# A change to a kernel

A Trainium2 kernel in raw Bass. Each change is traced through the code before it is run; then its result is given, and at the end why.

## The inputs

From the reference program:

~~~python
D_MODEL = 1024
BATCH = 1
SEQ = 1024
DEPTH = 1
CHUNK = 64
N_META = 16
HEAD_DIM = 64
SB_HEADS = 8
SWA_HEADS = 8
SWA_KV_HEADS = 2
SWA_GROUP = SWA_HEADS // SWA_KV_HEADS
SB_WIDTH = SB_HEADS * HEAD_DIM
SWA_WIDTH = SWA_HEADS * HEAD_DIM
SWA_KV_WIDTH = SWA_KV_HEADS * HEAD_DIM
MIX_WIDTH = SB_WIDTH + SWA_WIDTH
IN_WIDTH = 3 * SB_WIDTH + SWA_WIDTH + 2 * SWA_KV_WIDTH
IN_SPLITS = (SB_WIDTH, 2 * SB_WIDTH, 3 * SB_WIDTH, 3 * SB_WIDTH + SWA_WIDTH,
             3 * SB_WIDTH + SWA_WIDTH + SWA_KV_WIDTH)
SB_BLOCK = 128
WINDOW = 128
WINDOW_CHUNKS = WINDOW // CHUNK
ROPE_THETA = 10000.0
PEER_HEADS = 8
PEER_N_KEYS = 128
PEER_N_EXPERTS = PEER_N_KEYS * PEER_N_KEYS
PEER_KEY_DIM = 128
PEER_HALF = PEER_KEY_DIM // 2
PEER_TOPK = 16
PEER_TOKEN_BLOCK = 128
RMS_EPS = 1e-6
kernel_name = 'hybrid_stickbreak_swa_sink_peer_block'
_drawn_inputs = setup_inputs
def setup_inputs(seed: int = 0) -> dict:
    key = jax.random.key(seed)
    ks = jax.random.split(key, 16)
    f32 = jnp.float32
    nrm = lambda k, shape, s: jax.random.normal(k, shape, f32) * s
    return {
        'x': nrm(ks[0], (BATCH, SEQ, D_MODEL), 1.0),
        'meta_tokens': nrm(ks[1], (N_META, D_MODEL), 1.0),
        'ln_mix': 1.0 + nrm(ks[2], (DEPTH, D_MODEL), 0.02),
        'w_in': nrm(ks[3], (DEPTH, D_MODEL, IN_WIDTH), D_MODEL ** -0.5),
        'sb_out_norm': 1.0 + nrm(ks[4], (DEPTH, SB_WIDTH), 0.02),
        'swa_out_norm': 1.0 + nrm(ks[5], (DEPTH, SWA_WIDTH), 0.02),
        'sinks': nrm(ks[6], (DEPTH, SWA_HEADS), 0.5),
        'w_out': nrm(ks[7], (DEPTH, MIX_WIDTH, D_MODEL), MIX_WIDTH ** -0.5),
        'ln_ffn': 1.0 + nrm(ks[8], (DEPTH, D_MODEL), 0.02),
        'peer_query': nrm(ks[9], (DEPTH, D_MODEL, PEER_HEADS * PEER_KEY_DIM), D_MODEL ** -0.5),
        'peer_sub_keys': nrm(ks[10], (DEPTH, PEER_HEADS, 2, PEER_N_KEYS, PEER_HALF), PEER_HALF ** -0.5),
        'expert_u': nrm(ks[11], (DEPTH, PEER_N_EXPERTS, D_MODEL), D_MODEL ** -0.5),
        'expert_v': nrm(ks[12], (DEPTH, PEER_N_EXPERTS, D_MODEL), 0.1),
        'final_norm': 1.0 + nrm(ks[13], (D_MODEL,), 0.02),
    }
def setup_inputs(seed=0):
    import zlib
    import numpy as np
    out = dict(_drawn_inputs(seed))
    spreads = {}
    factors = {'sb_out_norm': 17.387,
     'swa_out_norm': 16.875,
     'sinks': 8.0,
     'ln_ffn': 30.244,
     'final_norm': 7.559}
    for name, (base, spread) in spreads.items():
        noise = np.random.default_rng([zlib.crc32(name.encode()), seed]).standard_normal(out[name].shape)
        drawn = base * np.exp(spread * noise) if base else spread * noise
        out[name] = __import__('jax').numpy.asarray(drawn.astype(out[name].dtype))
    for name, factor in factors.items():
        out[name] = (out[name] * factor).astype(out[name].dtype)
    return out
~~~

## The kernel

This version passes the check below. Parts that the changes do not touch are left out, as marked.

~~~python
from contextlib import ExitStack
import numpy as np
import concourse.bass as bass
from concourse import mybir
F32 = mybir.dt.float32
U32 = mybir.dt.uint32
ALU = mybir.AluOpType
ACT = mybir.ActivationFunctionType
AX = mybir.AxisListType
P = 128
D = 1024
SEQ = 1024
META = 16
HD = 64
HEADS = 8
PAIRS = HEADS // 2
DC = D // P
NT = SEQ // P
L = SEQ + META
QKW = 3 * P
VW = HEADS * HD + P
# ... lines 22 to 27 left out
NKEYS = 128
NEXP = NKEYS * NKEYS
TOPK = 16
PH = 8
K = PH * TOPK
NEG = -1e30
NB = 9
GRP = 2
NG = K // GRP
HALF = P // GRP
SEGS = []
_at = 0
for _a0, _na in ((0, 1), (1, 1), (2, 1), (3, 1), (4, 1), (5, 3), (8, 8)):
    _nb = TOPK // (_a0 + 1)
# ... lines 42 to 47 stand in the diff
def extent(g, j):
    return (P if j < NT else META), (P if j == 2 * g + 1 else 0), (P if 2 * g <= j < NT else 0)
FIRST_UNITS = [(p, j) for c in (0, 2) for j in (1, 0, NT) for p in (c, c + 1)]
FIRST_AT = 11
LATE = {0: (1, group_units(1, 4)), 1: (2, group_units(2, 2)), 3: (3, group_units(3, 2))}
LATE_OF = (0, 1, 1, 3, 3)
LATE_STEP = {0: (3, 2), 1: (2, 1), 3: (3, 2)}
LATE_AT = {f: [28 + LATE_STEP[f][0] * u // LATE_STEP[f][1] for u in range(len(units))]
           for f, (g, units) in LATE.items()}
LOGS, SOFT, LATER = 2, 4, 4
# ... lines 58 to 68 left out
def out_base(b, first):
    return since(0, lambda f: LATE[f][1][-1][0] + 1, b, first)
# ... lines 71 to 77 left out
QA, KA, QB, VA, KV = range(5)
UNIT_KINDS = [(m, p) for p in range(PAIRS) for m in (QA, KA, VA)] + [(KV, 0), (KV, 1)] + [(QB, p) for p in range(PAIRS)]
FRONT_KINDS = [(QB, p) for p in range(PAIRS)] + [(KV, 0)] + [(m, p) for p in range(PAIRS) for m in (QA, KA)]
CHUNKS = ([(m, p, 0, 1) for m, p in FRONT_KINDS] + [(m, p, 1, 2) for m, p in UNIT_KINDS]
          + [(m, p, 2, 4) for m, p in UNIT_KINDS])
NF = len(FRONT_KINDS)
# ... lines 84 to 90 stand in the diff
K_PIECE = {p: i for i, (m, p, tb, c) in enumerate(PIECES) if m == KA and tb == 0}
CHUNK_END = {c: i for i, (m, p, tb, c) in enumerate(PIECES)}
CHUNK_START = {c: i for i, (m, p, tb, c) in reversed(list(enumerate(PIECES)))}
# ... lines 94 to 110 stand in the diff
    return sum(len(parts) for parts in PARTS[:t]) + i + 1
ONE_MORE, NARROW, WIDE = 42, 56, STREAM_BLOCKS * NG
RING = [8, 7, 0, 4, 5, 6, 2, 3]
SLOT, BEFORE, _free = [], [], list(RING)
# ... lines 115 to 123 left out
    BEFORE.append(max((at for at in range(max(0, _G - NB), _G) if SLOT[at] == SLOT[_G]), default=None))
# ... lines 125 to 127 left out
C_IOTA = 6 * P
# ... lines 129 to 133 left out
class Own:
    def __init__(self, engine, semaphore):
        self.engine, self.semaphore, self.n = engine, semaphore, 0
    def link(self, instruction):
        self.n += 1
        instruction.then_inc(self.semaphore, 1)
        self.engine.wait_ge(self.semaphore, self.n)
# ... lines 141 to 145 left out
def block_program(nc, x, meta, w_chunks, w_v, consts, rope_cs, w_out, sinks, ln_ffn, fnorm,
                  w_query, keys_t, experts, out):
    with ExitStack() as ctx:
        def sb(name, words):
            return ctx.enter_context(nc.sbuf_tensor(name, [P, words], F32))
        def sem(name):
            return ctx.enter_context(nc.semaphore(name))
        def scratch(name, shape):
            return nc.dram_tensor(name, shape, F32, kind="Internal").ap()
        def parts(region, sizes):
            at, views = 0, []
# ... lines 157 to 162 left out
        ps = ctx.enter_context(nc.psum_tensor("ps", [P, 8, 512], F32))
# ... lines 164 to 170 left out
        iota = cst[:, C_IOTA:C_IOTA + NC]
# ... lines 172 to 184 left out
        xn0, vall = grid(xn0_v, DC), grid(vall_v, 3)
# ... lines 186 to 213 left out
        pT = pT_v.rearrange("p (a h n) -> p a h n", a=2, h=8)
        s_all = grid(pT_v, 2 * PH)
        ssb = grid(ssb_v[:, 0:HEADS * WIN], HEADS)
        sq = grid(sq_v, 8)
        hnT = grid(sq_v, DC)
        half = TOPK // 2 * NC
        eq_pT, eq_ssb = (
            grid(view[:, 0:2 * step], 2)[:, :, 0:half].rearrange("p u (k n) -> p u k n", n=NC)
            for view, step in ((pT_v, PH * NKEYS), (ssb_v, half)))
        qT = grid(qT_v, PH)
        ob = grid(qT_v[:, 0:512], 4)
        qb_v, vown, oa_v = parts(in_v, [512, P, 512])
        qb = grid(qb_v, 4)
        oa = grid(oa_v, 4)
        topv, topf = grid(topv_v, 16), grid(topf_v, 16)
        topi = grid(topf_v.bitcast(U32), 16)
        cs, ci = grid(cs_v, PH), grid(ci_v, PH)
        tops, posf = grid(tops_v, PH), grid(posf_v, PH)
        pos = grid(posf_v.bitcast(U32), PH)
# ... lines 233 to 261 left out
        r2 = small[:, 44:46]
# ... lines 263 to 278 left out
        consts_in, side_in, wv_in = sem("consts_in"), sem("side_in"), sem("wv_in")
        fnb_in, gain_in = sem("fnb_in"), sem("gain_in")
        xs_out, xs_in = sem("xs_out"), sem("xs_in")
        x_in = [sem(f"x_in{i}") for i in range(NT + 1)]
        squared, scaled, turned, xT_ready = sem("squared"), sem("scaled"), sem("turned"), sem("xT_ready")
        v_summed, v_kept, zeroed = sem("v_summed"), sem("v_kept"), sem("zeroed")
        side_out, v_out, kf_out = sem("side_out"), sem("v_out"), sem("kf_out")
        chunk_in = [sem(f"chunk_in{i}") for i in range(NF + 2)]
        stage_out = [sem(f"stage_out{i}") for i in range(STB)]
        proj_summed, proj_kept, turn_done, rope_done = (
            sem("proj_summed"), sem("proj_kept"), sem("turn_done"), sem("rope_done"))
# ... lines 290 to 296 stand in the diff
            sem("lz_half"), sem("lz_ready"), sem("llog_ready"), sem("lsp_ready"), sem("ltri_done"),
            sem("lacc_ready"), sem("lw_ready"), sem("lw_used"))
        lo_ready, lo_out = sem("lo_ready"), [sem(f"lo_out{i}") for i in range(2)]
        wout_in, wq_in = sem("wout_in"), sem("wq_in")
        wout_scaled = sem("wout_scaled")
        tile_in, score_done, max_ready, exp_ready, p_ready = (
            sem("tile_in"), sem("score_done"), sem("max_ready"), sem("exp_ready"), sem("p_ready"))
        pt_done, pt_kept_a, pt_kept_v, ob_done, ob_ready, ssq_done, r2_ready = (
            sem("pt_done"), sem("pt_kept_a"), sem("pt_kept_v"), sem("ob_done"), sem("ob_ready"),
            sem("ssq_done"), sem("r2_ready"))
        mix_done, h2_ready, h2_squared, hn_ready = (
            sem("mix_done"), sem("h2_ready"), sem("h2_squared"), sem("hn_ready"))
        hnT_done, hnT_kept, qT_done, qT_kept, key_done, key_kept = (
            sem("hnT_done"), sem("hnT_kept"), sem("qT_done"), sem("qT_kept"), sem("key_done"),
            sem("key_kept"))
        oa_in, gate_in, gate_exp, routed = sem("oa_in"), sem("gate_in"), sem("gate_exp"), sem("routed")
        rows_in = [sem(f"rows_in{i}") for i in range(NB)]
        idx_ready, dotted, diag_ready, rows_used = (
            sem("idx_ready"), sem("dotted"), sem("diag_ready"), sem("rows_used"))
        hs_in = sem("hs_in")
        gid_ready = sem("gid_ready")
        h2_copied, h2_free, h3_ready, h3_squared, out_ready, out_done = (
            sem("h2_copied"), sem("h2_free"), sem("h3_ready"), sem("h3_squared"), sem("out_ready"),
            sem("out_done"))
        passed = {}
        for name in ("pe", "act", "dve", "pool", "sp"):
            passed[name] = sem("passed_" + name)
        act_own, dve_own = sem("act_own"), sem("dve_own")
        def gate(eng, name, semaphore, value):
            eng.wait_ge(semaphore, value)
            eng.sem_inc(passed[name], 1)
# ... lines 328 to 330 left out
        def _(sp_eng):
# ... lines 332 to 446 left out
            def late_moves(b, first):
                g, units = LATE[first]
                ub, ob_ = unit_base(b, first), out_base(b, first)
                pairs = units[-1][0] + 1
# ... lines 451 to 465 left out
                at = NG * b + (11 if b else 16)
                for u, (i, j) in enumerate(units):
                    m = u % LKB
                    if u >= 2:
                        piece_moves(at, NG * b + load_group(first, u))
                        at = NG * b + load_group(first, u)
# ... lines 472 to 482 left out
                    else:
                        e.dma_start(grid(lkv[m][:, 0:META], 1), lkm_dram[:, pair_of(i), :]).then_inc(lkv_in[m], 16)
# ... lines 485 to 495 left out
                if b == STREAM_BLOCKS - 1:
                    stored(NP)
                    e.dma_start(fnb[:, :], fnorm.partition_broadcast(P)).then_inc(fnb_in, 16)
                gate(e, "sp", lw_used, ub + len(units))
                load_window(b + 2)
# ... lines 501 to 508 stand in the diff
                e.dma_start(out[P * b:P * b + P, :], h2cur[:, :]).then_inc(out_done, 16)
            for b in range(NT):
                if 0 < b < STREAM_BLOCKS:
                    e.wait_ge(h3_ready, b + 1)
# ... lines 513 to 518 stand in the diff
                    e.sem_inc(h2_free, 1)
                else:
                    piece_moves(0, 12)
# ... lines 522 to 531 left out
            for h in range(2):
                e.wait_ge(out_ready, NT + h)
                cols = slice(D // 2 * h, D // 2 * h + D // 2)
                e.dma_start(out[P * (NT - 1):P * NT, cols], h2cur[:, cols]).then_inc(out_done, 16)
            e.wait_ge(out_done, 16 * NT + 16)
        @block.gpsimd
        def _(pool):
            g = nc.gpsimd
            g.memset(vprev[:, :], 0.0).then_inc(zeroed, 1)
            g.memset(kbcur[:, META:META + CHUNK], 0.0).then_inc(zeroed, 1)
# ... lines 542 to 565 left out
            def add_group(b, late, u):
                at = NG * b + LATE_AT[late][u] + LATER + 4
# ... lines 568 to 595 left out
        def _(act):
            a = nc.scalar
            own = Own(act, act_own)
            link = own.link
# ... lines 600 to 611 left out
            def square_rows(k):
# ... lines 613 to 615 left out
                link(a.activation(pT_v[0:rows, D * (k % 2):D * (k % 2) + D], xt_of[n][0:rows, :], ACT.Square,
                                  accum_out=nssq[0:rows, k:k + 1]))
                rsqrt_of(nr[0:rows, k:k + 1], nssq[0:rows, k:k + 1], D).then_inc(squared, 1)
            def keep_values(k):
                n, rows = ((0, P), (1, P), (2, META))[k]
# ... lines 621 to 627 stand in the diff
                else:
                    a.activation(vall[0:rows, n, 0:512], ps[0:rows, 7, :], ACT.Copy)
                    own_values = (vown[:, :], vall[:, 1, 512:VW])[k]
                    a.activation(own_values, ps[0:rows, 6, 0:P], ACT.Copy).then_inc(v_kept, 1)
            for k in range(5):
                square_rows(k)
            def keep_piece(i):
# ... lines 635 to 637 left out
                sums = piece_sums(i, w)
                if tb == 0 and m in (QA, KA):
                    into = (q_first if m == QA else k_first)[:, p, :]
                elif tb == 0 and m == KV:
                    into = kb_first
                else:
                    s = STAGED.index(i)
                    into = stage[s % STB]
# ... lines 646 to 648 left out
                if m == QB and tb == 0:
                    a.activation(qb[:, p, :], sums[:, 0:P], ACT.Copy, scale=scale)
                    into, sums = into[:, 0:P], sums[:, P:GW]
# ... lines 652 to 654 left out
                a.activation(into, sums, ACT.Copy, scale=scale).then_inc(proj_kept, 1)
# ... lines 656 to 690 left out
            def tile_step(step, t):
# ... lines 692 to 703 left out
                elif step == "ob":
                    act.wait_ge(ob_done, t + 1)
                    a.activation(sq[:, 4:8, :], grid(ps[:, 6, :], 4), ACT.Square)
                    a.activation(ob[:, :, :], grid(ps[:, 6, :], 4), ACT.Copy).then_inc(ob_kept, 1)
                elif step == "oa":
# ... lines 709 to 712 left out
                    a.activation(sq[:, 0:4, :], oa[:, :, :], ACT.Square).then_inc(ob_ready, 1)
# ... lines 714 to 719 left out
                elif step == "ob_r2":
                    act.wait_ge(ob_summed, 1)
                    rsqrt_of(r2[:, 1:2], ps[:, 1, 0:1], HEADS * HD).then_inc(ob_scaled, 1)
                elif step == "r2":
                    act.wait_ge(ssq_done, t + 1)
                    if t:
                        rsqrt_mean(r2, ps[:, 7, 0:2], HEADS * HD).then_inc(r2_ready, 1)
                    else:
                        rsqrt_of(r2[:, 0:1], ps[:, 7, 0:1], HEADS * HD).then_inc(r2_ready, 1)
                elif step == "hnT":
                    for i in range(2):
                        act.wait_ge(hnT_done, 2 * t + i + 1)
                        a.activation(hnT[:, 4 * i:4 * i + 4, :], grid(ps[:, 2 + i, :], 4), ACT.Copy
                                     ).then_inc(hnT_kept, 1)
                elif step == "q0":
                    act.wait_ge(qT_done, 1)
                    a.activation(qT[:, 0, :], ps[:, 7, 0:P], ACT.Copy).then_inc(q0_kept, 1)
                elif step == "key0":
                    act.wait_ge(key0_done, 1)
                    a.activation(s_all[:, 0, :], ps[:, 1, 0:P], ACT.Copy)
                    a.activation(s_all[:, PH, :], ps[:, 7, 0:P], ACT.Copy).then_inc(key0_kept, 1)
                elif step[0] == "qT":
                    i = step[1]
                    act.wait_ge(qT_done, PH * t + 4 * i + 4)
                    h = 1 if t == 0 and i == 0 else 0
                    a.activation(qT[:, 4 * i + h:4 * i + 4, :], grid(ps[:, 4 + i, :], 4)[:, h:4, :], ACT.Copy
                                 ).then_inc(qT_kept, 1)
                elif step[0] == "keys":
                    for m, (i, bank) in enumerate(KEY_PARTS[step[1]]):
                        act.wait_ge(key_done, 4 * t + 2 * step[1] + m + 1)
                        h = 1 if t == 0 and step[1] == 0 else 0
                        a.activation(s_all[:, 4 * i + h:4 * i + 4, :], grid(ps[:, bank, :], 4)[:, h:4, :], ACT.Copy
                                     ).then_inc(key_kept, 1)
                elif step[0] == "gexp":
# ... lines 754 to 760 stand in the diff
                    keep_piece(PIECE_AT[s - 1])
                if s + 5 < len(TILES):
                    square_rows(s + 5)
# ... lines 764 to 778 left out
                    tile_step(("qT", 0), 0)
                    tile_step(("keys", 0), 0)
                if s == 24:
                    tile_step(("qT", 1), 0)
                    tile_step(("keys", 1), 0)
                if FIRST_AT <= s < FIRST_AT + DC:
                    c = (4, 5, 6, 7, 0, 1, 2, 3)[s - FIRST_AT]
                    if s == FIRST_AT:
                        act.wait_ge(wout_in, 16 * DC)
                    last = a.activation(wout[:, c, :], wout[:, c, :], ACT.Copy, scale=mixgain[:, c:c + 1])
                    if c in (7, 1, 3):
# ... lines 790 to 798 stand in the diff
                act.wait_ge(h3_ready, b + 2)
                link(a.activation(qT_v[:, :], h2cur[:, :], ACT.Square, accum_out=r4[:, 0:1]))
                if b < NT - 1:
                    log_exp_table()
                rsqrt_of(r4[:, 1:2], r4[:, 0:1], D).then_inc(h3_squared, 1)
            def experts_of(b, more, late=None):
                for n in range(NG):
                    act.wait_ge(dotted, K * b + GRP * (n + 1))
                    link(a.activation(actv[:, GRP * n:GRP * n + GRP], actv[:, GRP * n:GRP * n + GRP], ACT.Gelu))
                    act.wait_ge(gid_ready, NG * b + n + 1)
# ... lines 809 to 830 left out
        def _(dve):
            v = nc.vector
            own = Own(dve, dve_own)
            link = own.link
# ... lines 835 to 853 left out
            def keep_turned(k):
                n = TILES[k]
                rows = P if n < NT else META
                if n < 2 or n == NT:
                    at = P * n if n < NT else GW
                    into = xn0[:, :, at:at + rows]
                else:
                    into = xnT[:, n // 2 - 1, :, P * (n % 2):P * (n % 2) + P]
# ... lines 862 to 897 left out
            def late_softplus(b, first, u):
                g, units = LATE[first]
                r, c0, own_ = extent(g, units[u][1])
                sp = lsp3[u % 3][0:r, :, :]
                dve.wait_ge(llog_ready, unit_base(b, first) + u + 1)
                softplus(u, sp, sp[:, :, c0:GW], bank(u, r, c0), c0, own_)
            def late_out(b, first, i):
                if i >= 2:
                    dve.wait_ge(lo_out[i % 2], 8 * (out_base(b, first) + i - i % 2))
# ... lines 907 to 920 left out
            def top8(values, places, scores, rows):
                for row in rows:
                    last = v.max(values[:, row, 0:8], scores[:, row, :])
                link(last)
                for row in rows:
                    last = v.max_index(places[:, row, 0:8], values[:, row, 0:8], scores[:, row, :])
                link(last)
            def next8(values, places, scores, rows):
                for row in rows:
                    last = v.match_replace(scores[:, row, :], values[:, row, 0:8], scores[:, row, :], -3e38)
                link(last)
                for row in rows:
                    last = v.max(values[:, row, 8:16], scores[:, row, :])
                link(last)
                for row in rows:
                    last = v.max_index(places[:, row, 8:16], values[:, row, 8:16], scores[:, row, :])
                link(last)
# ... lines 938 to 951 stand in the diff
                if step == "rope":
                    k0 = META if t else 0
                    dve.wait_ge(tile_in, 16 + 80 * t)
# ... lines 955 to 964 left out
                elif step == "mask":
                    dve.wait_ge(score_done, t + 1)
                    if t >= 2 and t - 2 < len(LATE_OF):
                        first = LATE_OF[t - 2]
                        stored = out_base(t - 2, first) + LATE[first][1][-1][0] + 1
                        dve.wait_ge(lo_out[0], 8 * stored)
                        dve.wait_ge(lo_out[1], 8 * stored)
# ... lines 972 to 979 left out
                    v.tensor_scalar(nmx, mx, -1.0, None, ALU.mult).then_inc(max_ready, 1)
# ... lines 981 to 991 left out
                elif step == "ob_add":
# ... lines 993 to 997 left out
                    for i, bank in ((0, 6), (1, 0)):
                        v.scalar_tensor_tensor(out=hg[:, i, :], in0=ps[:, bank, :], scalar=r2[:, 1:2], in1=hg[:, i, :],
                                               op0=ALU.mult, op1=ALU.add).then_inc(ob_added, 1)
# ... lines 1001 to 1014 left out
                elif step == "h2":
# ... lines 1016 to 1020 left out
                    v.scalar_tensor_tensor(out=hg, in0=ps[:, 4:6, :], scalar=r2[:, 1:2], in1=hg,
                                           op0=ALU.mult, op1=ALU.add).then_inc(h2_ready, 1)
                elif step == "hn":
                    dve.wait_ge(h2_squared, t + 1)
                    polish(r3[:, 1:2], r3[:, 0:1], D)
                    for cols in (slice(0, D // 2), slice(D // 2, D)) if t == 0 else (slice(0, D),):
                        v.scalar_tensor_tensor(out=hnn[:, cols], in0=hs[:, cols], scalar=r3[:, 1:2], in1=lnb[:, cols],
                                               op0=ALU.mult, op1=ALU.mult).then_inc(hn_ready, 1)
                elif step[0] in ("scores", "numbers"):
                    h0, h1 = PARTS[t][step[1]]
# ... lines 1031 to 1045 stand in the diff
                    v.tensor_tensor(gn3[:, heads, :], tops[:, heads, :],
                                    tops[:, heads, 0:1].to_broadcast([P, h1 - h0, TOPK]), ALU.subtract
                                    ).then_inc(gate_in, 1)
                    if (t, step[1]) == (0, 0):
                        look_up(0, 1, 1, eq_ssb)
                        spread(idx[0], idxf, TOPK // 2, TOPK).then_inc(idx_ready, 1)
                    else:
                        spread(idx[t % 2], idxf, TOPK * h0, TOPK * h1).then_inc(idx_ready, 1)
                elif step[0] == "routed":
                    h0, h1 = PARTS[t][step[1]]
                    heads = slice(h0, h1)
                    dve.wait_ge(gate_exp, part_number(t, step[1]))
                    link(v.tensor_reduce(gsum[:, heads], gn3[:, heads, :], AX.X, ALU.add))
                    link(v.reciprocal(gsum[:, heads], gsum[:, heads]))
                    link(v.tensor_tensor(gn3[:, heads, :], gn3[:, heads, :],
# ... lines 1061 to 1076 stand in the diff
                    h = step[1]
                    look_up(h, 0, 2, eq_pT if (h < PH // 2 if t else h in (2, 3)) else eq_ssb)
                elif step[0] == "pick":
                    tile_step(("best", step[1]), t)
# ... lines 1081 to 1087 stand in the diff
                at_first.update({(30, 31, 33, 34)[h]: ("top", h), 37 + 3 * h: ("best", h), 38 + 3 * h: ("look", h)})
# ... lines 1089 to 1104 stand in the diff
                    dve.wait_ge(lw_used, len(FIRST_UNITS) * c // 8)
                    first_out(c // 2 - 2)
                    first_out(c // 2 - 1)
                if 0 <= c < len(FIRST_UNITS) // 2:
# ... lines 1109 to 1115 stand in the diff
                        dve.wait_ge(proj_summed, NF)
                        dve.wait_ge(hn_ready, 2)
# ... lines 1118 to 1120 left out
            def add_rows(b):
                dve.wait_ge(rows_used, K * b + K + NB)
                hg = h2cur[:, :].rearrange("p (a n) -> p a n", a=2)
                v.tensor_tensor(hg, ps[:, 0:2, :], hg, ALU.add).then_inc(h3_ready, 1)
            def finish(b):
# ... lines 1126 to 1133 left out
                for h in range(2 if b == NT - 1 else 1):
                    cols = slice(D // 2 * h, D // 2 * h + D // 2) if b == NT - 1 else slice(0, D)
                    v.scalar_tensor_tensor(out=h2cur[:, cols], in0=h2cur[:, cols], scalar=r4[:, 1:2], in1=gain[:, cols],
                                           op0=ALU.mult, op1=ALU.mult).then_inc(out_ready, 1)
            def gated_ident(m):
                b, n = m // NG, m % NG
                for i, (h0, h1) in enumerate(PARTS[b]):
                    if n == TOPK // GRP * h0:
                        dve.wait_ge(routed, part_number(b, i))
                if m >= 3:
                    dve.wait_ge(diag_ready, GRP * (m - 2))
                v.tensor_tensor(gid[m % 3][:, :, :], ident64.unsqueeze(1).to_broadcast([P, GRP, HALF]),
                                gates[b % 2][:, GRP * n:GRP * n + GRP].unsqueeze(2).to_broadcast([P, GRP, HALF]),
                                ALU.mult).then_inc(gid_ready, 1)
# ... lines 1148 to 1188 left out
        def _(pe):
            t_ = nc.tensor
# ... lines 1191 to 1205 left out
            def sum_values(k):
                at, rows = ((0, P), (P, P), (GW, META))[k]
                if k == 0:
                    pe.wait_ge(wv_in, 16)
                    pe.wait_ge(rope_done, 1)
                else:
                    pe.wait_ge(v_kept, k)
# ... lines 1213 to 1219 stand in the diff
                        for c in range(DC):
                            last = t_.matmul(ps[0:rows, bank, 0:w], xn0[:, c, at:at + rows], wv[:, c, c0:c0 + w],
                                             start=c == 0, stop=c == DC - 1)
                last.then_inc(v_summed, 1)
            def sum_piece(i):
# ... lines 1225 to 1227 left out
                if i in (0, 4, NF):
                    gate(pe, "pe", xT_ready, {0: 2, 4: 3, NF: 5}[i])
                if i == NF + NU:
                    gate(pe, "pe", xs_in, 16)
                if i == NF + 1:
# ... lines 1233 to 1240 stand in the diff
                    at = STREAM_GROUPS[i - NH]
                    after = STREAM_GROUPS[i - NH - 1] if i > NH else -1
                    if i == NH:
# ... lines 1244 to 1304 left out
            def first_weigh(u):
                p, j = FIRST_UNITS[u]
                r, c0, own = extent(0, j)
# ... lines 1308 to 1315 stand in the diff
                g, units = LATE[first]
                i, j = units[u]
                r, c0, own = extent(g, j)
# ... lines 1319 to 1352 left out
            def tile_step(step, t):
# ... lines 1354 to 1386 left out
                elif step == "pv":
# ... lines 1388 to 1391 left out
                    for h in range(2):
                        cols = slice(HD * h, HD * h + HD)
# ... lines 1394 to 1412 left out
                elif step[0] == "mix":
# ... lines 1414 to 1416 left out
                    into = 2 + i
# ... lines 1418 to 1421 left out
                    if t == 0 and i == 2:
                        pe.wait_ge(ob_kept, 1)
                        into = 6
                    if t == 0 and i == 3:
                        pe.wait_ge(proj_kept, NF + 1)
                        into = 0
# ... lines 1428 to 1441 left out
                elif step[0] == "query":
# ... lines 1443 to 1446 left out
                    into = ps[:, 7, 0:P] if (t, h) == (0, 0) else ps[:, 4 + h // 4, P * (h % 4):P * (h % 4) + P]
# ... lines 1448 to 1454 left out
                elif step == "key0":
                    pe.wait_ge(q0_kept, 1)
                    pe.wait_ge(proj_kept, NF + 3)
# ... lines 1458 to 1460 left out
                    last.then_inc(key0_done, 1)
                elif step[0] == "keys":
                    if 0 < t <= STREAM_BLOCKS and step[1]:
                        gate(pe, "pe", proj_kept, pieces_by(NG * (t - 1) + KEYS_AT))
                    pe.wait_ge(qT_kept, 2 * t + 1 + step[1])
                    for i, bank in KEY_PARTS[step[1]]:
# ... lines 1467 to 1477 stand in the diff
                   24: [("query", h) for h in range(5, PH)] + [("keys", 1)]}
            idle_products(11)
            for k in range(2):
# ... lines 1481 to 1505 left out
            at = {1: ["turn"], 3: ["scores"], 7: ["pT"], 9: ["pv"], 10: [("mix", 0)], 11: [("mix", 1)], 12: ["ssq", ("mix", 2)],
# ... lines 1507 to 1509 left out
            at_first = {0: ["turn"], 3: ["scores"], 10: ["pT"], 12: ["pv"], 13: [("mix", 0)], 14: [("mix", 1)], 15: ["ssq", ("mix", 2)],
# ... lines 1511 to 1570 left out
def kernel(x, meta_tokens, ln_mix, w_in, sb_out_norm, swa_out_norm, sinks, w_out, ln_ffn, peer_query,
# ... lines 1572 to 1598 left out
    for name, array in given:
        arrays["in_" + name] = np.ascontiguousarray(array)
        args.append(nc.dram_tensor("in_" + name, array.shape, F32, kind="ExternalInput").ap())
# ... lines 1602 to 1605 left out
~~~

## The check

Each version is built for the chip and then run in the instruction-level simulator with its race detector on. The run must end, and the outputs must be finite and agree with the reference within bounds. A version can fail by a data race, a semaphore race, a deadlock, NaN or inf, wrong values, a read of memory that it has not written, or a refusal by the build. The simulator fills memory that was never written with NaN and refuses most reads of bytes that still belong to an earlier tile.

## Change 1, to the kernel above

~~~diff
--- before.py
+++ after.py
@@ -42,6 +42,10 @@
     SEGS.append((_a0, _na, _nb, _at))
     _at += _na * _nb
 NC = _at
+LEAD, NL = [], 0
+for _a0, _na, _nb in ((0, 1, 8), (1, 1, 4), (2, 1, 2), (3, 1, 2), (4, 4, 1)):
+    LEAD.append((_a0, _na, _nb, NL))
+    NL += _na * _nb
 GW = 2 * P
 def group_units(g, pairs):
     return [(i, j) for i in range(pairs) for j in list(range(2 * g + 1, -1, -1)) + [NT]]
@@ -84,7 +88,7 @@
 NU = len(UNIT_KINDS)
 PIECES = [(m, p, tb, c) for c, (m, p, t0, t1) in enumerate(CHUNKS) for tb in range(t0, t1)]
 NP = len(PIECES)
-NH = NF + 5
+NH = NF + 4
 SPARE = NF + 11
 STB = 4
 STAGED = [i for i, (m, p, tb, c) in enumerate(PIECES) if m == QB or tb]
@@ -94,17 +98,17 @@
 CHUNK_HOME = [c if c < NF else NF + ((c - NF) % 2 if c < SPARE else 1) for c in range(len(CHUNKS))]
 NEXT_CHUNK = {c: next((a for a in range(max(c + 1, NF), len(CHUNKS)) if CHUNK_HOME[a] == CHUNK_HOME[c]), None)
               for c in range(NF, len(CHUNKS))}
-FRONT_AT = list(range(13)) + [14, 17, 20, 25, 26]
+FRONT_AT = list(range(13)) + [14, 17, 20, 25]
 PIECE_AT = dict(zip(FRONT_AT, range(NH)))
 NS = max(PIECE_AT) + 1
-STREAM_GROUPS = ([1, 2, 4, 6, 7, 8, 9, 11, 13, 21, 23, 33, 35] + [NG + n for n in (0, 1, 4, 5, 9, 10, 17, 18, 21, 22, 25, 26, 33, 34, 43, 44, 53, 54)]
-                 + [2 * NG + n for n in (0, 1, 4, 5, 9, 10, 17, 18, 21, 22, 25, 26, 33, 34, 43, 44, 51, 52)])
+STREAM_GROUPS = ([0, 1, 2, 4, 6, 7, 8, 9, 11, 13, 21, 23, 33, 35]
+                 + [NG * b + n for b in (1, 2) for n in (0, 1, 4, 5, 9, 10, 17, 18, 21, 22, 25, 26, 33, 35, 43, 45, 51, 53)])
 STREAM_AT = {n: NH + k for k, n in enumerate(STREAM_GROUPS)}
 STREAM_BLOCKS = 3
 SSQ_AT, KEYS_AT = (15, 12, 12), 29
 def pieces_by(n):
     return NH + sum(at <= n for at in STREAM_GROUPS)
-PIECE_BANK = [i % 2 for i in range(NF)] + [0, 1, 1, 0, 1] + [7] * (NP - NH)
+PIECE_BANK = [i % 2 for i in range(NF)] + [0, 1, 1, 0] + [7] * (NP - NH)
 PIECE_BEFORE = [max((j for j in range(i) if PIECE_BANK[j] == PIECE_BANK[i]), default=None) for i in range(NP)]
 PARTS = [((0, 1), (1, 2), (2, 4), (4, 6), (6, 8))] + [((0, 4), (4, 8))] * (NT - 1)
 def part_number(t, i):
@@ -290,7 +294,7 @@
         oa_first, fo_out = sem("oa_first"), sem("fo_out")
         kb_out, idx_half = sem("kb_out"), sem("idx_half")
         ob_kept, ob_summed, ob_scaled, ob_added = sem("ob_kept"), sem("ob_summed"), sem("ob_scaled"), sem("ob_added")
-        q0_kept, key0_done, key0_kept = sem("q0_kept"), sem("key0_done"), sem("key0_kept")
+        q0_kept, key0_done, key0_kept, key0_read = sem("q0_kept"), sem("key0_done"), sem("key0_kept"), sem("key0_read")
         eps_set = sem("eps_set")
         lq_in, lkv_in = [sem(f"lq_in{i}") for i in range(2)], [sem(f"lkv_in{i}") for i in range(LKB)]
         lz_half, lz_ready, llog_ready, lsp_ready, ltri_done, lacc_ready, lw_ready, lw_used = (
@@ -501,8 +505,10 @@
                 for p in range(pairs):
                     if last_of(first, p) + LKB >= len(units):
                         store_out(p)
-                gate(e, "sp", lo_out[0], 8 * (ob_ + pairs))
-                gate(e, "sp", lo_out[1], 8 * (ob_ + pairs))
+            def late_half(b, first):
+                stored_out = out_base(b, first) + LATE[first][1][-1][0] + 1
+                gate(e, "sp", lo_out[0], 8 * stored_out)
+                gate(e, "sp", lo_out[1], 8 * stored_out)
                 load_first_half(b + 2)
             def store_block(b):
                 e.wait_ge(out_ready, b + 1)
@@ -513,6 +519,8 @@
                     e.dma_start(hnn[:, :], fnorm.partition_broadcast(P)).then_inc(gain_in, 16)
                     piece_moves(NG * b, NG * b + 2)
                 if b:
+                    if b - 1 < len(LATE_OF):
+                        late_half(b - 1, LATE_OF[b - 1])
                     store_block(b - 1)
                     piece_moves(NG * b + 2, NG * b + 6)
                     e.wait_ge(out_done, 16 * b)
@@ -621,7 +629,7 @@
                 act.wait_ge(v_summed, k + 1)
                 if k == 2:
                     far, cut = ps[HALF:HALF + META, 6, :], VW // 2
-                    a.activation(vall[0:META, 2, 0:cut], ps[0:META, 7, 0:cut], ACT.Copy)
+                    a.activation(vall[0:META, 2, 0:cut], ps[0:META, 6, 0:cut], ACT.Copy)
                     a.activation(vall[0:META, 2, cut:512], far[:, 0:512 - cut], ACT.Copy)
                     act.wait_ge(zeroed, 2)
                     a.activation(vprev[0:META, :], far[:, 512 - cut:VW - cut], ACT.Copy).then_inc(v_kept, 1)
@@ -754,7 +762,7 @@
                     h0, h1 = PARTS[t][step[1]]
                     act.wait_ge(gate_in, part_number(t, step[1]))
                     a.activation(gn[:, TOPK * h0:TOPK * h1], gn[:, TOPK * h0:TOPK * h1], ACT.Exp).then_inc(gate_exp, 1)
-            at0 = {9: ["exp", ("V", 0)], 10: ["pT"], 11: [("V", 1)], 12: [("V", 2)], 14: ["ob"], 16: ["ob_r2"], 19: ["oa", "r2"],
+            at0 = {9: ["exp", ("V", 0)], 10: ["pT"], 11: [("V", 1)], 13: [("V", 2)], 14: ["ob"], 16: ["ob_r2"], 19: ["oa", "r2"],
                    20: ["h2sq"], 22: ["hnT"], 23: ["q0", "key0"], 25: [("gexp", 0)]}
             for s in range(NS + 1):
                 if s - 1 in PIECE_AT:
@@ -790,9 +798,9 @@
                         last.then_inc(wout_scaled, 1)
             at = {5: "exp", 8: "pT", 10: "ob", 11: "oa", 13: "r2", 16: "h2sq", 19: "hnT", 24: ("qT", 0),
                   26: ("keys", 0), 28: ("qT", 1), 30: ("keys", 1), 50: ("gexp", 0)}
-            at_first = {7: "exp", 12: "pT", 14: "ob", 15: "oa", 17: "r2", 20: "h2sq", 23: "hnT", 26: ("qT", 0),
+            at_first = {6: "exp", 12: "pT", 14: "ob", 15: "oa", 17: "r2", 20: "h2sq", 23: "hnT", 26: ("qT", 0),
                         28: ("keys", 0), 29: ("qT", 1), 30: ("keys", 1), 50: ("gexp", 0)}
-            own_first, own_at = {2: ("gexp", 1), 10: ("gexp", 2), 21: ("gexp", 3), 31: ("gexp", 4)}, {23: ("gexp", 1)}
+            own_first, own_at = {5: ("gexp", 1), 12: ("gexp", 2), 21: ("gexp", 3), 31: ("gexp", 4)}, {23: ("gexp", 1)}
             def finish(b):
                 if b == NT - 1:
                     log_exp_table()
@@ -938,14 +946,26 @@
             def top16(values, places, scores, rows):
                 top8(values, places, scores, rows)
                 next8(values, places, scores, rows)
-            def look_up(h, half0, halves, eq):
+            def number(heads, second, cols):
+                v.tensor_copy(topf[:, second, cols], topi[:, second, cols])
+                link(v.tensor_copy(topf[:, heads, cols], topi[:, heads, cols]))
+                link(v.tensor_scalar(topf[:, heads, cols], topf[:, heads, cols], float(NKEYS), None, ALU.mult))
+            def pair_up(into, both, heads, second, segments):
+                n = heads.stop - heads.start
+                for a0, na, nb, at in segments:
+                    last = v.tensor_tensor(
+                        into[:, heads, at:at + na * nb].rearrange("p h (a b) -> p h a b", a=na),
+                        both[:, heads, a0:a0 + na].unsqueeze(3).to_broadcast([P, n, na, nb]),
+                        both[:, second, 0:nb].unsqueeze(2).to_broadcast([P, n, na, nb]), ALU.add)
+                link(last)
+            def look_up(h, half0, halves, eq, among=NC):
                 cols = slice(TOPK // 2 * half0, TOPK // 2 * (half0 + halves))
                 link(v.tensor_copy(posf[:, h, cols], pos[:, h, cols]))
-                every = [P, halves, TOPK // 2, NC]
-                eq = eq[:, 0:halves]
-                link(v.tensor_tensor(eq, iota.unsqueeze(1).unsqueeze(1).to_broadcast(every),
+                every = [P, halves, TOPK // 2, among]
+                eq = eq[:, 0:halves, :, 0:among]
+                link(v.tensor_tensor(eq, iota[:, 0:among].unsqueeze(1).unsqueeze(1).to_broadcast(every),
                                      grid(posf[:, h, cols], halves).unsqueeze(3).to_broadcast(every), ALU.is_equal))
-                link(v.tensor_tensor(eq, eq, ci[:, h, :].unsqueeze(1).unsqueeze(1).to_broadcast(every), ALU.mult))
+                link(v.tensor_tensor(eq, eq, ci[:, h, 0:among].unsqueeze(1).unsqueeze(1).to_broadcast(every), ALU.mult))
                 link(v.tensor_reduce(grid(idxf3[:, h, cols], halves), eq, AX.X, ALU.add))
             dve.wait_ge(side_in, 16 * N_SIDE)
             def tile_step(step, t):
@@ -1031,15 +1051,8 @@
                     heads, second = slice(h0, h1), slice(PH + h0, PH + h1)
                     both, into = (topv, cs) if step[0] == "scores" else (topf, ci)
                     if step[0] == "numbers":
-                        v.tensor_copy(topf[:, second, :], topi[:, second, :])
-                        link(v.tensor_copy(topf[:, heads, :], topi[:, heads, :]))
-                        link(v.tensor_scalar(topf[:, heads, :], topf[:, heads, :], float(NKEYS), None, ALU.mult))
-                    for a0, na, nb, at in SEGS:
-                        last = v.tensor_tensor(
-                            into[:, heads, at:at + na * nb].rearrange("p h (a b) -> p h a b", a=na),
-                            both[:, heads, a0:a0 + na].unsqueeze(3).to_broadcast([P, h1 - h0, na, nb]),
-                            both[:, second, 0:nb].unsqueeze(2).to_broadcast([P, h1 - h0, na, nb]), ALU.add)
-                    link(last)
+                        number(heads, second, slice(TOPK // 2 if (t, h0) == (0, 0) else 0, TOPK))
+                    pair_up(into, both, heads, second, SEGS)
                 elif step[0] == "gate":
                     h0, h1 = PARTS[t][step[1]]
                     heads = slice(h0, h1)
@@ -1061,16 +1074,27 @@
                                          gsum[:, heads].unsqueeze(2).to_broadcast([P, h1 - h0, TOPK]), ALU.mult))
                     spread(gates[t % 2], gn, TOPK * h0, TOPK * h1).then_inc(routed, 1)
                 elif step[0] == "top":
-                    if t == 0 and step[1] == 0:
-                        gate(dve, "dve", key0_kept, 1)
-                    elif step[1] % 4 == 0 or (t, step[1]) == (0, 1):
+                    if step[1] % 4 == 0 or (t, step[1]) == (0, 1):
                         gate(dve, "dve", key_kept, 4 * t + 2 + 2 * (step[1] // 4))
                     top16(topv, topi, s_all, (step[1], PH + step[1]))
                 elif step[0] == "open":
-                    top8(tops, pos, cs, (0,))
-                    look_up(0, 0, 1, eq_ssb)
+                    gate(dve, "dve", key0_done, 1)
+                    for row, sums in ((0, ps[:, 1, 0:P]), (PH, ps[:, 7, 0:P])):
+                        last = v.max(topv[:, row, 0:8], sums)
+                    link(last)
+                    for row, sums in ((0, ps[:, 1, 0:P]), (PH, ps[:, 7, 0:P])):
+                        last = v.max_index(topi[:, row, 0:8], topv[:, row, 0:8], sums)
+                    last.then_inc(key0_read, 1)
+                    dve.wait_ge(key0_read, 1)
+                    heads, second = slice(0, 1), slice(PH, PH + 1)
+                    pair_up(cs, topv, heads, second, LEAD)
+                    number(heads, second, slice(0, TOPK // 2))
+                    pair_up(ci, topf, heads, second, LEAD)
+                    top8(tops, pos, cs[:, :, 0:NL], (0,))
+                    look_up(0, 0, 1, eq_ssb, NL)
                     spread(idx[0], idxf, 0, TOPK // 2).then_inc(idx_half, 1)
-                    next8(tops, pos, cs, (0,))
+                    gate(dve, "dve", key0_kept, 1)
+                    next8(topv, topi, s_all, (0, PH))
                 elif step[0] == "best":
                     top16(tops, pos, cs, (step[1],))
                 elif step[0] == "look":
@@ -1081,7 +1105,7 @@
                     tile_step(("look", step[1]), t)
             at = {2: "rope", 4: "mask", 6: "norm", 8: "pT", 14: "r2", 15: "h2", 17: "hn", 33: ("scores", 0), 34: ("numbers", 0),
                   49: ("gate", 0), 52: ("routed", 0)}
-            at_first = {1: "rope", 5: "mask", 9: "norm", 12: "pT", 18: "r2", 19: "h2", 21: "hn", 35: ("scores", 0),
+            at_first = {1: "rope", 5: "mask", 7: "norm", 12: "pT", 18: "r2", 19: "h2", 21: "hn", 35: ("scores", 0),
                         36: ("numbers", 0), 49: ("gate", 0), 52: ("routed", 0)}
             for h in range(4):
                 at.update({(27, 28, 30, 31)[h]: ("top", h), 36 + 4 * h: ("pick", h)})
@@ -1089,16 +1113,17 @@
             at_own = {1: [("top", 4)], 5: [("top", 5)], 7: [("top", 6)], 10: [("top", 7)], 11: [("scores", 1)],
                       12: [("numbers", 1)], 13: [("pick", 4)], 16: [("pick", 5)], 18: [("pick", 6)], 20: [("pick", 7)],
                       21: [("gate", 1)], 25: [("routed", 1)]}
-            own_first = {0: [("look", 1)], 1: [("gate", 1)], 2: [("top", 2)], 3: [("top", 3)],
-                         4: [("routed", 1), ("scores", 2), ("numbers", 2)], 6: [("best", 2), ("best", 3)],
-                         7: [("look", 2)], 8: [("look", 3)], 9: [("gate", 2)], 10: [("top", 4)], 11: [("routed", 2)],
-                         13: [("top", 5)], 14: [("scores", 3), ("numbers", 3)], 15: [("best", 4), ("best", 5)],
-                         16: [("look", 4)], 17: [("look", 5)], 18: [("gate", 3)], 20: [("top", 6)], 22: [("top", 7)],
+            own_first = {0: [("top", 1)], 2: [("scores", 1), ("numbers", 1), ("best", 1)], 3: [("look", 1)],
+                         4: [("gate", 1), ("top", 2)], 6: [("routed", 1), ("top", 3)], 7: [("scores", 2), ("numbers", 2)],
+                         8: [("best", 2), ("best", 3)], 9: [("look", 2)], 10: [("look", 3)], 11: [("gate", 2)],
+                         13: [("routed", 2), ("top", 4)], 14: [("top", 5)], 15: [("scores", 3), ("numbers", 3)],
+                         16: [("best", 4), ("best", 5)], 17: [("look", 4)], 18: [("look", 5)],
+                         20: [("gate", 3), ("top", 6)], 22: [("top", 7)],
                          23: [("scores", 4), ("numbers", 4)], 24: [("routed", 3)], 25: [("best", 6), ("best", 7)],
                          26: [("look", 6)], 27: [("look", 7)], 28: [("gate", 4)], 32: [("routed", 4)]}
             at0 = {7: "rope", 8: "mask", 9: "norm", 10: "pT", 17: "ob_add", 20: "r2", 21: "h2", 22: "hn", 23: "repeat",
-                   24: ("top", 0), 25: ("scores", 0), 26: ("numbers", 0), 27: ("open", 0), 28: ("gate", 0),
-                   29: ("top", 1), 30: ("routed", 0), 31: ("scores", 1), 32: ("numbers", 1), 33: ("best", 1)}
+                   24: ("open", 0), 25: ("scores", 0), 26: ("numbers", 0), 27: ("best", 0), 28: ("gate", 0),
+                   29: ("routed", 0)}
             for s in range(max(at0) + 1):
                 c = s - FIRST_AT
                 if c in (4, 8):
@@ -1109,7 +1134,7 @@
                     first_softplus(2 * c)
                     first_softplus(2 * c + 1)
                 if s in at0:
-                    if at0[s] == ("top", 0):
+                    if at0[s] == ("open", 0):
                         dve.wait_ge(kf_out, 16 * 2 * PAIRS)
                         dve.wait_ge(kb_out, 16)
                     if at0[s] == "repeat":
@@ -1213,7 +1238,7 @@
                 if k == 2:
                     for c in range(DC):
                         for i in range(2):
-                            last = t_.matmul(ps[HALF * i:HALF * i + META, 7 - i, 0:VW // 2], xn0[:, c, at:at + META],
+                            last = t_.matmul(ps[HALF * i:HALF * i + META, 6, 0:VW // 2], xn0[:, c, at:at + META],
                                              wv[:, c, VW // 2 * i:VW // 2 * i + VW // 2], start=c == 0, stop=c == DC - 1)
                 else:
                     for bank, c0, w in ((7, 0, 512), (6, 512, P)):
@@ -1233,8 +1258,6 @@
                     gate(pe, "pe", ob_added, 1)
                 if i == NF + 3:
                     gate(pe, "pe", ob_added, 2)
-                if i == NF + 4:
-                    gate(pe, "pe", key0_kept, 1)
                 if PIECE_BEFORE[i] is not None:
                     gate(pe, "pe", proj_kept, PIECE_BEFORE[i] + 1)
                 if i >= NH:
@@ -1308,8 +1331,8 @@
                 if u == len(FIRST_UNITS) // 2:
                     gate(pe, "pe", oa_first, 2)
                 gate(pe, "pe", lw_ready, u + 1)
-                if u == 0:
-                    gate(pe, "pe", v_kept, 3)
+                if u in (0, 4):
+                    gate(pe, "pe", v_kept, 2 if u == 0 else 3)
                 unit_weigh(ps[:, 7, GW * (p % 2):GW * (p % 2) + GW], c0, r, vall[:, min(j, 2), P * p:P * p + P],
                            grid(fw[:, u % 2, :], 2), j == 1 and p % 2 == 0, j == NT)
             def late_scores(b, first, u, h):
@@ -1467,11 +1490,12 @@
                         rows = slice(HD * (i // 2), HD * (i // 2) + HD)
                         if bank == 7 and t == 0:
                             gate(pe, "pe", key0_kept, 1)
+                            gate(pe, "pe", key0_read, 1)
                         for h in range(1 if t == 0 and step[1] == 0 else 0, 4):
                             last = t_.matmul(ps[:, bank, P * h:P * h + P], qT[rows, 4 * (i % 2) + h, :],
                                              keysT[rows, 4 * (i % 2) + h, :], start=True, stop=True)
                         last.then_inc(key_done, 1)
-            at0 = {7: ["turn"], 8: ["scores"], 9: [("V", 0)], 10: ["pT"], 11: [("V", 1)], 12: [("V", 2)], 14: ["pv"],
+            at0 = {7: ["turn"], 8: ["scores"], 9: [("V", 0)], 10: ["pT"], 11: [("V", 1)], 13: [("V", 2)], 14: ["pv"],
                    15: ["ob_sum", ("mix", 2)], 16: [("mix", 3)], 18: [("mix", 0, 0, 2), ("mix", 1, 0, 2)],
                    19: ["ssq", ("mix", 0, 2, 4), ("mix", 1, 2, 4)], 22: ["hnT"],
                    23: [("query", 0), ("query", 1, 0, 2), "key0", ("query", 1, 2, DC), ("query", 2), ("query", 3), ("query", 4), ("keys", 0)],
~~~

### Trace

1. Hunks in order.
- `LEAD`, `NL`: a second segment table for 8 winners.
- `NH` goes from NF+5 to NF+4. `FRONT_AT`, `STREAM_GROUPS` and `PIECE_BANK` move piece 17 from bank 1 to streamed bank 7.
- New semaphore `key0_read`.
- SP: the `lo_out` gates and `load_first_half` move from the end of `late_moves` to `late_half`, called one block later.
- ACT `keep_values(2)`: its first half is read from bank 6 instead of bank 7.
- ACT tables: V2 at 13, exp at 6, gexp 1 at 5, gexp 2 at 12.
- DVE: helpers `number` and `pair_up`; `look_up` gains `among`; "numbers" converts fewer columns for part 0.
- DVE "open" reads PSUM banks 1 and 7 directly. The DVE tables are rearranged.
- PE: `sum_values(2)` uses only bank 6; the `i == NF + 4` gate goes; `first_weigh` waits for `v_kept` 2, then 3; "keys" gains a `key0_read` gate; V2 at 13.

2. Counts. NF = 4+1+8 = 13, NP = 13+18+36 = 67, and NH = 17. `FRONT_AT` has 13+4 = 17 entries. `STREAM_GROUPS` has 14+18+18 = 50, and 17+50 = 67. `PIECE_BANK` has 13+4+50 = 67. The counts agree. NS becomes 26, and ACT's `range(NS + 1)` reaches 26, which keeps piece 16 (PE step 25).

3. Piece 17 without its gate: does it overwrite key0 sums? It now goes to bank 7 with `PIECE_BEFORE` None, as the old first streamed piece did. On PE, "keys" with `bank == 7 and t == 0` passes `key0_kept` and `key0_read` earlier in the program. The body of `if i == NH:` is left out. Bank 1 has no later front piece, and the expert sums in banks 0 and 1 follow those same gates on PE.

4. `sum_values(2)`: two groups are open in bank 6, both with `start=c == 0`. Does one clear the other? Outputs are at partitions 0–15 and 64–79, which are quadrants 0 and 2. The Trainium skill's PSUM page makes the zero region bank × written quadrants, so they are independent. The width is 320 fp32, under 512. ACT reads `ps[0:META, 6, 0:cut]` and `far`, matching the writes. PE waits for `v_kept` 2 before the group, so the bank 6 read of k = 1 is over.

5. `first_weigh`: `FIRST_UNITS` gives j = 1 for u = 0, 1, j = 0 for u = 2, 3 and j = NT for u = 4, 5. So `vall[:, 2]` is first read at u = 4, gated on 3. Bank 7 was last read by `keep_values(1)`, covered by 2. PE's exact placement of u = 4 against V2 is left out; at u = 0 the old code needed V2, and the new requirement comes four units later.

6. LEAD: the rank rule (a+1)(b+1) ≤ 8 gives 8+4+2+2+4 = 20 = NL. Any top-8 sum lies among them, since `topv` is sorted. `iota[:, 0:among]` and `ci[:, h, 0:among]` use the same LEAD layout. The first eight of the later `top16` are the same fp32 sums in the same order.

7. `topf` and `topi` are the same bytes, so is anything converted twice? "open" converts columns 0:8. `next8` then writes `topi` 8:16 only, and "numbers" converts `slice(TOPK // 2 ..., TOPK)` for (0, 0). Each column is converted once. `pos` 0:8 is rewritten as integers by ("best", 0), but only 8:16 is looked up after that by `look_up(0, 1, 1, eq_ssb)`. `idx[0]` keeps 0:8 from "open".

8. `s_all` rows 0 and PH: `next8` follows `gate(dve, "dve", key0_kept, 1)`, so the copied rows exist. Rows 1 and up are gated by `key_kept`. `match_replace` finds the same values there, since an fp32 Copy does not change them.

9. "norm" at 7 now comes before look 2 and look 3, at 9 and 10, which write `eq_pT`; formerly it followed them. Could ACT's "pT" at 12 overwrite `eq_pT` under DVE? ACT first waits `dotted` and `gid_ready` for its group, and `gid_ready` is raised from DVE by `gated_ident`. The call order is left out. ACT also takes ("gexp", 2) in group 12, after DVE's gate 2 at 11. No printed line shows an overlap.

10. Part pipeline: gate 1 at 4, gexp 5, routed 6; head 1 starts at group 8. Gate 2 at 11, gexp 12, routed 13; head 2 starts at group 16. Each is produced before `gated_ident` waits on it. The gaps of one step equal the old 9, 10, 11 of part 2, so no cycle appears.

11. SP: `stored_out` equals the old `ob_ + pairs`. `late_half(b - 1)` loads half a tile for b+1, whose rope comes in block b; it is issued before `store_block(b - 1)`, and the `lo_out` stores it needs were already issued in block b−1. No backward wait is visible.

12. Deadlock by `key0_read`: PE "keys" now waits on DVE "open". Besides `kf_out` and `kb_out`, that waits for `key0_done`, raised by PE before "keys". `key0_kept` comes from ACT at 23. No cycle.

13. Reads of the key0 sums. ACT: `act.wait_ge(key0_done, 1)`, then `a.activation(s_all[:, 0, :], ps[:, 1, 0:P], ACT.Copy)`, then bank 7. DVE: `gate(dve, "dve", key0_done, 1)`, then `v.max(...)` on `ps[:, 1, 0:P]`, then bank 7, then `max_index` on both. What orders ACT's reads against DVE's? `key0_kept` is waited on by DVE only after these reads, just before `next8`. `key0_read` is waited on by PE and DVE, never by ACT before its copies. Nothing orders them: both engines start on bank 1, all four quadrants, from one increment. The old code let DVE read only `s_all` after `key0_kept`.

14. Is read against read harmless? No byte changes, so a byte-level race rule would not object. The Trainium skill's PSUM page, however, counts ScalarE and VectorE reads of one bank × quadrant as a collision, with wrong data for colliding readers. This suspicion stays open as a real bank conflict. Whether the detector checks pairs of reads is not settled by any line.

15. Weighing: arithmetic, counts, conversions and waits close where printed. The one unclosed place is the unordered double read of banks 1 and 7 at key0, met in the front part before the first indices. A bank conflict is the likeliest failure; a detector that looks only at writes would let the version pass.

Verdict before the run: it fails with a data race (chance of passing: 52 in 100).

### Result

The version failed with a data race.

~~~text
PsumBankConflict: PSUM bank conflict (core 0): DVE READ(ps) and the earlier Activation READ(ps) both use PSUM bank 1, partitions 0-31, and nothing orders them: the earlier instruction is Activation instruction #137 and engine DVE is only synchronized with Activation instructions through #136.
Prior Instruction I-6507 : ACT Activation wait:S[key0_done]>=1 out=[dt.float32@r_wk_set:[[12320, 128], [1, 128]]] in=[dt.float32@ps_set+512:[[4096, 128], [1, 128]], 0, 1, 0] func=ActivationFunctionType.Copy 
Current Instruction I-11834 : DVE Max out=[dt.float32@r_wk_set+9344:[[12320, 128], [1, 8]]] in=[dt.float32@ps_set+512:[[4096, 128], [1, 128]]] 
~~~

## Trying a fix

Steps 13 and 14 found it: the message's DVE Max on `ps_set+512` is `v.max` in "open", and Activation #137 is the first "key0" copy, waiting only for `key0_done`. DVE is ordered through #136, one short. Making ACT wait for `key0_read` orders banks 1 and 7 and keeps DVE's early reads.

~~~diff
--- before.py
+++ after.py
@@ -745,4 +745,5 @@
                 elif step == "key0":
                     act.wait_ge(key0_done, 1)
+                    act.wait_ge(key0_read, 1)
                     a.activation(s_all[:, 0, :], ps[:, 1, 0:P], ACT.Copy)
                     a.activation(s_all[:, PH, :], ps[:, 7, 0:P], ACT.Copy).then_inc(key0_kept, 1)
~~~

`key0_read` rises with the last `max_index`, so both ACT copies follow every DVE read of the two banks, and DVE meets `key0_kept` only afterwards. The new risk is a cycle: ACT now stops at "key0" until DVE has passed `kf_out` and `kb_out`, whose stores rest partly on left-out SP lines. The earlier "norm" and the moved `late_half` could also hide a second fault. A pass is more likely than not. Chance of passing: 66 in 100.

The patched version failed with a data race.

~~~text
RaceCondition: Single-core race (core 0)
WRITE(small) without proper synchronization with prior op READ(small) which is DVE instruction #313, but this WRITE is only synchronized with DVE instructions through #311.
Prior Instruction I-12074 : DVE TensorScalarPtr out=[dt.float32@small_set+12:[[64, 128], [1, 8]]] in=[dt.float32@small_set+4:[[64, 128], [1, 8]], -1] op0=AluOpType.mult reverse0=False op1=AluOpType.bypass reverse1=False apply_transpose=False is_tensor_scalar_addr=False is_scalar_tensor_tensor=False is_tensor_tensor_scan=False negate_second_output=False  update:S[max_ready]++1
Current Instruction I-12082 : DVE TensorReduce wait:S[gate_exp]>=2 out=[dt.float32@small_set+5:[[64, 128], [1, 1]]] in=[dt.float32@r_wk_set+11952:[[12320, 128], [16, 1], [1, 16]]] op=AluOpType.add axis=AxisListType.X  update:S[dve_own]++1
~~~

### A second try, on top of the first

The bank conflict no longer stops the run; a second fault that it hid now shows. DVE #313 reads the eight words from `small`+4 while writing `nmx` and raising `max_ready`: this is "mask". The later TensorReduce, waiting for `gate_exp` 2, is ("routed", 1) of block 0; it writes `gsum` column 1 at `small`+5, inside those words. DVE is synchronized only through #311. The change moved ("routed", 1) from group 4, ahead of "mask" at 5, to 6, between "mask" and "norm". A bare wait would end this race, yet "norm" or "exp" may still use those words in left-out lines. Moving "mask", "exp" and "norm" to 7, 8 and 9 keeps the new head schedule and puts the reduce and its linked readers first. ("routed", 2) at 13 still follows "norm".

~~~diff
--- before.py
+++ after.py
@@ -800,5 +800,5 @@
             at = {5: "exp", 8: "pT", 10: "ob", 11: "oa", 13: "r2", 16: "h2sq", 19: "hnT", 24: ("qT", 0),
                   26: ("keys", 0), 28: ("qT", 1), 30: ("keys", 1), 50: ("gexp", 0)}
-            at_first = {6: "exp", 12: "pT", 14: "ob", 15: "oa", 17: "r2", 20: "h2sq", 23: "hnT", 26: ("qT", 0),
+            at_first = {8: "exp", 12: "pT", 14: "ob", 15: "oa", 17: "r2", 20: "h2sq", 23: "hnT", 26: ("qT", 0),
                         28: ("keys", 0), 29: ("qT", 1), 30: ("keys", 1), 50: ("gexp", 0)}
             own_first, own_at = {5: ("gexp", 1), 12: ("gexp", 2), 21: ("gexp", 3), 31: ("gexp", 4)}, {23: ("gexp", 1)}
@@ -1107,5 +1107,5 @@
             at = {2: "rope", 4: "mask", 6: "norm", 8: "pT", 14: "r2", 15: "h2", 17: "hn", 33: ("scores", 0), 34: ("numbers", 0),
                   49: ("gate", 0), 52: ("routed", 0)}
-            at_first = {1: "rope", 5: "mask", 7: "norm", 12: "pT", 18: "r2", 19: "h2", 21: "hn", 35: ("scores", 0),
+            at_first = {1: "rope", 7: "mask", 9: "norm", 12: "pT", 18: "r2", 19: "h2", 21: "hn", 35: ("scores", 0),
                         36: ("numbers", 0), 49: ("gate", 0), 52: ("routed", 0)}
             for h in range(4):
~~~

In block 0 ("routed", 1) at 6 precedes "mask" at 7, and its last read of `gsum` is linked, so the shared words pass cleanly. "mask", "exp" and "norm" stay one group apart, and "norm" returns to 9, just ahead of PE's "pT" at 10. Two risks remain: score sums stay in PSUM two groups longer, and `eq_pT` is used at 10, near ACT's "pT". Another hidden fault is possible. Chance of passing: 66 in 100.

The patched version passed the check.

The run confirms that neither report returns; the two hunks of the second try were run only together, on top of the first try, and the patched version was not run on a chip. The patch cures both faults. The overlap of ACT's copies with DVE's reads goes, and the earlier "exp" and "norm" at 6 and 7 are given up, as is "mask" at 5. The second try guessed at left-out lines: a bare wait was not tried. PE's `key0_read` gate is now implied by `key0_kept`.

## Why change 1 failed

The rule is on the Trainium skill's PSUM page: ScalarE and VectorE accesses to one bank × quadrant collide, reads against reads included, with error 1004 and wrong data for colliding readers. A chip would meet the collision when the two reads overlap in time (not run). Before the change DVE read only the SBUF copy `s_all`, after `key0_kept`. Bank 7 had the same gap; its conflict is likely.

The second fault has another rule: the race detector does not take DVE's program order as completion. A DVE write over words that an earlier DVE instruction reads needs a wait that covers that reader, or an explicit drain between the two. The old tables kept ("routed", 1) ahead of "mask" and ("routed", 2) two groups after "norm".

The trace in hindsight. The verdict named the right kind of failure, although its stated chance of passing, 52 in 100, leaned slightly the other way. Step 13 decided it, and step 14 supplied the bank rule; the result settles step 14's doubt, since the checker does report a pair of reads. Step 15 is wrong to call the double read the one unclosed place: step 10 followed the new order of gate, gexp and routed but did not compare the words of `small` that "mask" and ("routed", 1) share. The lines that place `mx` and `gsum` in `small` are left out, and only the second message shows the overlap. Steps 3, 5, 9 and 11 rested partly on left-out lines; the patched version keeps the changes of steps 3, 5 and 11 and passed in the simulator, but it takes back the earlier "norm" of step 9.

To carry over. When a change makes VectorE read a PSUM result directly that ScalarE also copies out, check that a wait, direct or through another engine, puts one engine's read after the completion of the other's: a shared wait on the matmul does not separate two reads of one bank and quadrant. When a change reorders a schedule table, check which steps share scratch words and which wait lay between them.
